# A change to a kernel

A Trainium2 kernel in raw Bass. Each change is traced through the code before it is run; then its result is given, and at the end why.

## The inputs

From the reference program:

~~~python
D_MODEL = 1024
BATCH = 1
SEQ = 256
DEPTH = 1
HEAD_DIM = 64
N_NSA_HEADS = 8
N_NSA_KV = 2
NSA_REP = N_NSA_HEADS // N_NSA_KV
N_FOX_HEADS = 4
N_SB_HEADS = 4
D_NSA = N_NSA_HEADS * HEAD_DIM
D_FOX = N_FOX_HEADS * HEAD_DIM
D_SB = N_SB_HEADS * HEAD_DIM
D_MIX = D_NSA + D_FOX + D_SB
N_NSA_BRANCH = 3
CMP_LEN = 32
CMP_STRIDE = 16
CMP_HIDDEN = 128
SEL_LEN = 64
SEL_TOPK = 16
WINDOW = 512
Q_BLOCK = 128
N_EXPERTS = 32
TOP_K = 4
D_EXPERT = D_MODEL
SWIGLU_LIMIT = 7.0
SWIGLU_ALPHA = 1.702
MOE_BLOCK = 256
DEEPNORM_ALPHA = (2 * DEPTH) ** 0.25
DEEPNORM_BETA = (8 * DEPTH) ** -0.25
LN_EPS = 1e-5
RMS_EPS = 1e-6
NEG_INF = -1e30
FORGET_BIAS_INIT = 3.0
COL_NSA_Q = D_NSA
COL_NSA_KV = N_NSA_BRANCH * 2 * N_NSA_KV * HEAD_DIM
COL_NSA_GATE = N_NSA_BRANCH * N_NSA_HEADS
COL_FOX_QKV = 3 * D_FOX
COL_FOX_F = N_FOX_HEADS
COL_SB_QKV = 3 * D_SB
OFF_NSA_KV = COL_NSA_Q
OFF_NSA_GATE = OFF_NSA_KV + COL_NSA_KV
OFF_FOX_QKV = OFF_NSA_GATE + COL_NSA_GATE
F32 = jnp.float32
~~~

The reference program's inputs, by name, type and shape:

~~~text
x: float32 [1, 256, 1024]
w_in: float32 [1, 1024, 2844]
b_in: float32 [1, 2844]
cmp_pos_k: float32 [1, 32, 64]
cmp_pos_v: float32 [1, 32, 64]
cmp_w1_k: float32 [1, 2048, 128]
cmp_w2_k: float32 [1, 128, 64]
cmp_w1_v: float32 [1, 2048, 128]
cmp_w2_v: float32 [1, 128, 64]
g_out: float32 [1, 1024]
w_out: float32 [1, 1024, 1024]
ln1_g: float32 [1, 1024]
ln1_b: float32 [1, 1024]
router_w: float32 [1, 1024, 32]
router_b: float32 [1, 32]
w_gate_up: float32 [1, 32, 1024, 2048]
b_gate_up: float32 [1, 32, 2048]
w_down: float32 [1, 32, 1024, 1024]
b_down: float32 [1, 32, 1024]
ln2_g: float32 [1, 1024]
ln2_b: float32 [1, 1024]
~~~

## The kernel

This version passes the check below. Parts that the changes do not touch are left out, as marked.

~~~python
from contextlib import ExitStack
import concourse.bass as bass
from concourse import mybir
ALU = mybir.AluOpType
ACT = mybir.ActivationFunctionType
AX = mybir.AxisListType
F32 = mybir.dt.float32
BF16 = mybir.dt.bfloat16
U32 = mybir.dt.uint32
I32 = mybir.dt.int32
P = 128
TOKENS = 256
TB = TOKENS // P
D = 1024
KT = D // P
DH = 64
CMP_LEN, CMP_STRIDE, CMP_BLOCKS = 32, 16, 16
N_EXPERTS = 32
TOP_K = 4
PAIRS = N_EXPERTS // 2
IN_ORDER = 3
# ... lines 22 to 24 left out
EXPERTS_PADDED = N_EXPERTS + 2
GU_CHUNKS = 4
DN_CHUNKS = 4
assert KT == 2 * GU_CHUNKS == 2 * DN_CHUNKS
ALPHA = 2.0 ** 0.25
# ... lines 30 to 33 left out
NOT_ROUTED = -4096.0
# ... lines 35 to 42 left out
def hybrid_layer(nc, x, w_in, b_in, pos_k, pos_v, w1_k, w2_k, w1_v, w2_v, g_out, w_out, ln1_g, ln1_b,
                 router_w, router_b, w_gu, b_gu, w_dn, b_dn, ln2_g, ln2_b, out):
    with ExitStack() as ctx:
        def sb(name, cols, dt=F32):
            return ctx.enter_context(nc.sbuf_tensor(name, [P, cols], dt))
# ... lines 48 to 69 left out
            def take(cols, **shape):
                a = region[:, at[0]:at[0] + cols]
                at[0] += cols
                if shape:
                    names = " ".join(shape)
                    a = a.rearrange(f"p ({names}) -> p {names}", **shape)
                return a
            return take
        X = sb("X", TB * D)
        x_sb = X[:, :].rearrange("p (b d) -> p b d", b=TB)
# ... lines 80 to 83 left out
        take = carver(S2[:, :])
        x1T = take(KT * TOKENS, k=KT, t=TOKENS)
# ... lines 86 to 89 left out
        rw = take(KT * N_EXPERTS, k=KT, e=N_EXPERTS)
        take = carver(S2[:, KT * TOKENS:])
# ... lines 92 to 94 left out
        take = carver(S2[:, :])
# ... lines 96 to 99 left out
        actT = take(512, c=4, s=P)
        ysb = take(1024, n=2, d=512)
# ... lines 102 to 109 left out
        CT = take(TB * P, b=TB, t=P)
        oh = take(TB * P, b=TB, s=P)
        sel = take(2 * SLOTS, e=2, s=SLOTS)
# ... lines 113 to 123 stand in the diff
        pidx = take(SLOTS)
        posm = take(EXPERTS_PADDED * TB, e=EXPERTS_PADDED, b=TB)
        wts = take(EXPERTS_PADDED * TB, e=EXPERTS_PADDED, b=TB)
        lg = take(TB * N_EXPERTS, b=TB, e=N_EXPERTS)
        msk = take(TB * N_EXPERTS, b=TB, e=N_EXPERTS)
# ... lines 129 to 131 left out
        rb = take(N_EXPERTS)
# ... lines 133 to 136 left out
        curx = take(2)
        xw = take(2)
        ecnt = take(2)
# ... lines 140 to 145 stand in the diff
        take = carver(reg_b)
        QUARTER = GU // GU_CHUNKS
        qn = take(4 * TOKENS, r=4, t=TOKENS)
# ... lines 149 to 153 left out
        take = carver(reg_b[:, QUARTER:])
# ... lines 155 to 164 left out
        take = carver(reg_b[:, QUARTER:QUARTER + 4096])
# ... lines 166 to 168 left out
        take = carver(reg_b[:, QUARTER + 4096:QUARTER + 4096 + 4 * 288])
# ... lines 170 to 172 left out
        take = carver(reg_b[:, kv2_at:QUARTER])
# ... lines 174 to 177 left out
        take = carver(S2[:, 5888:])
# ... lines 179 to 187 left out
        take = carver(reg_a[:, 0:GU // 2])
# ... lines 189 to 192 left out
        sp = [take(768) for _ in range(2)]
# ... lines 194 to 199 left out
        lgT = S2[:, 6400:6656].rearrange("p (b t) -> p b t", b=TB)
        take = take_b
# ... lines 202 to 217 left out
        PB = [ctx.enter_context(nc.psum_tensor(f"PB{i}", [P, 512], F32)) for i in range(8)]
# ... lines 219 to 227 left out
        s_gul = [[sem(f"s_gul{e}{c}") for c in range(GU_CHUNKS)] for e in range(2)]
        s_dnl = [[sem(f"s_dnl{e}{c}") for c in range(DN_CHUNKS)] for e in range(2)]
# ... lines 230 to 254 left out
        NU = len(units)
        NSA = 8
        op_order = [(0, b, h) for b in range(TB) for h in range(2)] + \
# ... lines 258 to 263 stand in the diff
        def need(eng, what):
            n, v = ready[what]
            eng.wait_ge(s[n], v)
        def chain(eng, name):
            n = [0]
            def link(ins):
                n[0] += 1
                ins.then_inc(s[name], 1)
                eng.wait_ge(s[name], n[0])
            return link
        @block.sync
        def _(sp_):
            sp = sp_
            sp.dma_start(x_sb, x[0].rearrange("(b p) d -> p b d", p=P)).then_inc(s["x_in"], 16)
# ... lines 278 to 288 left out
            def load_gu(i, par, c):
                kk = KT // GU_CHUNKS
                src = gu_v[2 * i + par] if isinstance(i, int) else gu_v[bass.ds(2 * i + par, 1)].rearrange("e p h m n -> (e p) h m n")
                sp.dma_start(gu_slot[par][:, kk * c:kk * c + kk, :], src[:, c // 2, 2 * (c % 2):2 * (c % 2) + 2, :]).then_inc(s_gul[par][c], 16)
# ... lines 293 to 296 left out
            def count_extra_blocks(e):
                n = sp.value_load(nx[0:1, e:e + 1] if isinstance(e, int) else nx[0:1, bass.ds(e, 1)], min_val=0, max_val=MAX_EXTRA)
                sp.reg_add(xcount, xcount, n)
# ... lines 300 to 313 left out
            for t, src in ((lng, ln1_g), (lnb, ln1_b)):
                sp.dma_start(t, src[0:1, :].broadcast_to([P, D])).then_inc(s["ln_ld"], 16)
# ... lines 316 to 332 left out
            sp.wait_ge(s["nx_ok"], 1)
            def next_gu(i, par):
                for c in range(GU_CHUNKS):
                    xc = use_by_extra_blocks(c)
                    sp.wait_ge(s["guc"], i * (2 * GU_CHUNKS) + (par * GU_CHUNKS + c + 1))
                    sp.wait_ge(s["xguc"], xc)
                    load_gu(i + 1, par, c)
            def next_dn(i, par):
                for c in range(DN_CHUNKS):
                    xc = use_by_extra_blocks(c)
                    sp.wait_ge(s["dn_used"], i * (2 * DN_CHUNKS) + (par * DN_CHUNKS + c + 1))
                    sp.wait_ge(s["xdnc"], xc)
                    load_dn(i + par, 1 - par, c)
            with sp.Fori(0, PAIRS - 1 - IN_ORDER) as i:
                for par in range(2):
# ... lines 348 to 358 stand in the diff
            sp.wait_ge(s["xguc"], use_by_extra_blocks(GU_CHUNKS - 1))
            for t, src in ((fg, ln2_g), (fb, ln2_b)):
                sp.dma_start(t, src[0:1, :].broadcast_to([P, D])).then_inc(s["ln2_ld"], 16)
# ... lines 362 to 367 left out
        @block.gpsimd
        def _(pool):
            link = chain(pool, "p_self")
# ... lines 371 to 376 stand in the diff
                        pattern=[[-1, P]], channel_multiplier=1))
            sel_op(out=causal[:, P:384], in_=causal[:, P:384], compare_op=ALU.is_ge, fill=MASKED, base=P,
                   pattern=[[-1, 256]], channel_multiplier=1).then_inc(s["tables"], 1)
            pool.iota(dist[:, 0:P], [[1, P]], base=0, channel_multiplier=-1,
                      allow_small_or_imprecise_dtypes=True).then_inc(s["tables"], 1)
            pool.iota(dist[:, P:384], [[1, 256]], base=-P, channel_multiplier=-1,
# ... lines 383 to 386 left out
            sel_op(out=le_ones[:, 0:P], in_=le_ones[:, 0:P], compare_op=ALU.is_ge, fill=0.0, base=0,
                   pattern=[[1, P]], channel_multiplier=-1).then_inc(s["tables"], 1)
            link(pool.memset(neg_ge, -1.0))
            sel_op(out=neg_ge, in_=neg_ge, compare_op=ALU.is_ge, fill=0.0, base=0,
                   pattern=[[-1, P]], channel_multiplier=1).then_inc(s["tables"], 1)
# ... lines 392 to 394 left out
            pool.tensor_scalar(pidx[32:64, :], pidx[32:64, :], -32.0, None, ALU.add).then_inc(s["tables"], 1)
            pool.wait_ge(s["tables"], 7)
            link(pool.memset(avail, 1.0))
            sel_op(out=avail[:, 0:1], in_=avail[:, 0:1], compare_op=ALU.is_ge, fill=0.0, base=-(CMP_LEN - 1),
                   pattern=[[0, 1]], channel_multiplier=1).then_inc(s["tables"], 1)
# ... lines 400 to 402 left out
            sel_op(out=before[:, 0:P], in_=before[:, 0:P], compare_op=ALU.is_ge, fill=0.0, base=-1,
                   pattern=[[1, P]], channel_multiplier=-1).then_inc(s["tables"], 1)
# ... lines 405 to 407 left out
            link(sel_op(out=vmask, in_=vmask, compare_op=ALU.is_ge, fill=0.0, base=0, pattern=[[-16, 8]],
                        channel_multiplier=1))
            sel_op(out=vmask, in_=vmask, compare_op=ALU.is_ge, fill=0.0, base=15, pattern=[[16, 8]],
                   channel_multiplier=-1).then_inc(s["masks"], 1)
            pool.memset(kcz, 0.0).then_inc(s["masks"], 1)
            link(pool.memset(cm, 0.0))
            sel_op(out=cm, in_=cm, compare_op=ALU.is_ge, fill=MASKED, base=-(CMP_LEN - 1),
                   pattern=[[P, TB], [-CMP_STRIDE, 16]], channel_multiplier=1).then_inc(s["masks"], 1)
            pool.wait_ge(s["proj"], NL)
            for t, base, fill in ((strict_add, 0.0, MASKED), (strict_01, 1.0, 0.0)):
                link(pool.memset(t, base))
                link(sel_op(out=first_keys(t), in_=first_keys(t), compare_op=ALU.is_ge, fill=fill, base=-1,
                            pattern=[[0, 2], [1, 256]], channel_multiplier=-1))
                sel_op(out=last_keys(t), in_=last_keys(t), compare_op=ALU.is_ge, fill=fill, base=-1,
                       pattern=[[0, 2], [1, P]], channel_multiplier=-1).then_inc(s["masks"], 1)
            for j in range(2):
# ... lines 424 to 426 left out
                pool.tensor_tensor(zm[j], zc[j], strict_add, ALU.add).then_inc(s["zmk"], 1)
# ... lines 428 to 440 left out
        def _(act):
# ... lines 442 to 482 left out
            act.activation(gs, gs, ACT.Exp, scale=-1.0).then_inc(s["g_exp"], 1)
# ... lines 484 to 486 left out
            act.activation(PcT, PB[4][:, 0:256], ACT.Copy).then_inc(s["csc"], 1)
# ... lines 488 to 496 left out
            def pta(u):
# ... lines 498 to 500 left out
                act.activation(PT[u % 2][:, 0:384], PB[4][:, 0:384], ACT.Copy).then_inc(s["pta"], 1)
            def squares(i):
                kind, r = o_order[i]
                last = {"nsa": 2 * r + 2, "fox": 9 + r, "sb": NU + 1 + r}[kind]
                act.wait_ge(s["pv"], last)
                ps = PB[6 + i % 2][:, 0:256]
                g = {"nsa": 0, "fox": 1, "sb": 2}[kind]
                first = r == 0
# ... lines 509 to 511 left out
                act.activation(oT[:, i, :], ps, ACT.Copy, scale=cols[:, G_OUT_COL + i:G_OUT_COL + i + 1]).then_inc(s["oscaled"], 1)
            for t in range(NSA + 3):
                if t < NSA:
                    exps(t)
                if t == 1:
                    act.wait_ge(s["pct"], 1)
                    act.activation(PcT, PB[5][:, 0:256], ACT.Copy).then_inc(s["pct_sb"], 1)
# ... lines 519 to 531 left out
            act.activation(y[:, 1, :], x_sb[:, 1, :], ACT.Copy, scale=ALPHA).then_inc(s["xa"], 1)
# ... lines 533 to 552 left out
            act.dma_start(bgu[32:32 + N_EXPERTS, 0:D], b_gu[0][:, D:2 * D]).then_inc(s["bgu_ld"], 16)
            for b in range(TB):
                for h in range(2):
                    act.wait_ge(s["x1t"], 2 * b + h + 1)
                    act.activation(x1T[:, 4 * h:4 * h + 4, P * b:P * b + P],
# ... lines 558 to 564 stand in the diff
                act.dma_start(ysb[32 * r:32 * r + 32, h, :], b_dn[0][:, 512 * h:512 * h + 512]).then_inc(s["bdn_ld"], 16)
            for b in range(TB):
                act.wait_ge(s["ract"], b + 1)
                act.activation(lg[:, b, :], lg[:, b, :], ACT.Exp).then_inc(s["rsum"], 1)
            def slots_to_sbuf(h, bank, n):
                act.wait_ge(s["ga"], n)
                act.activation(xg[:, 4 * h:4 * h + 4, :].rearrange("p k s -> p (k s)"), PB[bank][:, :], ACT.Copy)\
# ... lines 572 to 576 left out
            def extra_slots():
# ... lines 578 to 580 left out
                act.activation(xrows, PB[4][:, 0:256], ACT.Copy).then_inc(s["xgs"], 1)
                act.wait_ge(s["xgt"], xc)
                act.activation(yx[:, 0:KT * XSLOTS], PB[4][:, 256:512], ACT.Copy).then_inc(s["xxg"], 1)
# ... lines 584 to 594 left out
            def extra_outputs():
                act.wait_ge(s["xdnc"], act.snap(act.snap(xcount, min_val=0, max_val=96) * 4 + DN_CHUNKS, min_val=1, max_val=4 * 97))
                act.activation(yx, PB[6][:, :], ACT.Copy).then_inc(s["xyd"], 1)
# ... lines 598 to 600 left out
            def act_columns(bank, n):
                act.wait_ge(s["at"], n)
                act.activation(actT[:, :, :].rearrange("p c s -> p (c s)"), PB[bank][:, :], ACT.Copy)\
                   .then_inc(s["actT"], 1)
            def combine_weights(n):
                act.wait_ge(s["ct"], n)
                act.wait_ge(s["comb"], n)
                act.activation(CT[:, :, :].rearrange("p b t -> p (b t)"), PB[6][:, 0:256], ACT.Copy)\
                   .then_inc(s["ct_sb"], 1)
            def expert_output(e, n):
                act.wait_ge(s["dn_used"], n * DN_CHUNKS)
                act.activation(ysb[64 * e:64 * e + 64, 1, :], PB[7][64:128, :], ACT.Copy).then_inc(s["ysb_ok"], 1)
            def extra_blocks(t):
                n = act.value_load(nx[0:1, t:t + 1] if isinstance(t, int) else nx[0:1, bass.ds(t, 1)], min_val=0,
                                   max_val=MAX_EXTRA)
                with act.If(n > 0):
                    with act.Fori(0, n):
                        extra_slots()
                        extra_sigmoid()
                        extra_act_copy()
# ... lines 621 to 634 stand in the diff
                act_columns(5, 2 * i + 2)
                slots_to_sbuf(1, 4, 2 * i + 4)
                expert_output(1, 2 * i + 2)
                sigmoid(2 * i + 3)
# ... lines 639 to 658 stand in the diff
            def every_fourth(a, m):
                return a.rearrange("p (q m) -> p m q", m=4)[:, m, :]
            def mm(o, l, r, start, stop):
                return mm_(o, l, r, start=start, stop=stop, skip_group_check=True)
            pe.wait_ge(s["cst"], 1)
            for n in (4, 4, 1):
                mm(PB[7][:, 0:P * n], ident, ident.unsqueeze(1).broadcast_to([P, n, P]), True, True)
            pe.wait_ge(s["x_in"], 16)
            for b4 in range(4):
                for k in (2 * b4, 2 * b4 + 1):
                    for b in range(TB):
                        ins = tr(PB[b4][:, (k % 2) * 256 + P * b:(k % 2) * 256 + P * b + P],
                                 x_sb[:, b, P * k:P * k + P], ident)
                ins.then_inc(s["xt_ps"], 1)
            pe.wait_ge(s["rows_ld"], 16 * 8)
            tr(PB[7][:, 0:N_ROWS], rows[0:N_ROWS, :], ident[0:N_ROWS, 0:N_ROWS]).then_inc(s["rows_ps"], 1)
            pe.wait_ge(s["xt_sb"], 4)
# ... lines 676 to 681 stand in the diff
                grp = fdict[base][2] if base in fdict else toks[base][3]
                pe.wait_ge(s_win[grp], 16)
                if n >= NL:
# ... lines 685 to 688 left out
                for k in range(KT):
                    if base in fdict:
                        c = fdict[base][1]
# ... lines 692 to 747 left out
            def transposes(u):
                pe.wait_ge(s["scaled"], u + 1)
                l = L[u % 3]
                for h in range(2):
# ... lines 752 to 759 left out
                    tr(PB[4 + h][:, 256:384], l[:, 384 + 256 * h:512 + 256 * h], ident).then_inc(s["pts"], 1)
            def values(u):
# ... lines 762 to 768 left out
                for h in range(2):
# ... lines 770 to 772 left out
                    first = kind == "fox" or (kind == "sel" and r % 2 == 0)
# ... lines 774 to 846 left out
            def out_project(n):
# ... lines 848 to 850 left out
                if n >= 6:
                    pe.wait_ge(s["ymix"], n - 4)
# ... lines 853 to 882 left out
            pe.wait_ge(s["ymix"], 1)
# ... lines 884 to 892 left out
            out_project(5)
            group_squares(2)
            for n in range(6, 12):
# ... lines 896 to 908 stand in the diff
                        if k < 2:
                            ins.then_inc(s[("xguc", "xdnc")[k]], 1)
                    ins.then_inc(s["x1t"], 1)
                if b == 0:
                    pe.wait_ge(s["ymix"], 11)
                stay_busy(PB[3], 1)
                for k in range(KT):
# ... lines 916 to 935 stand in the diff
                        ins = mm(PB[bank][:, P * k:P * k + P], x_sb[:, b, P * (4 * h + k):P * (4 * h + k) + P],
                                 oh[:, b, :], k == 0 and b == 0, b == TB - 1)
                if k == 3:
                    ins.then_inc(s["ga"], 1)
            def combine(parts=range(4)):
                for n in parts:
                    b, h = n // 2, n % 2
                    ins = mm(acc(b, h)[:, :], CT[:, b, :], ysb[:, h, :], False, False)
                if n == 3:
                    ins.then_inc(s["comb"], 1)
            def gate_up_chunk(c, e):
                for k in range(2 * c, 2 * c + 2):
                    for n in range(4):
                        ins = mm(PB[4 + n // 2][64 * (n % 2):64 * (n % 2) + 64, :], xg[:, k, 64 * e:64 * e + 64],
                                 gu_slot[e][:, k, 512 * n:512 * n + 512], k == 0, False)
                return ins
# ... lines 952 to 957 left out
            def gate_up_bias(e):
                for n in range(4):
                    r = 32 * (n // 2)
                    ins = mm(PB[4 + n // 2][64 * (n % 2):64 * (n % 2) + 64, :], sel[r:r + 32, e, :],
                             bgu[r:r + 32, 512 * (n % 2):512 * (n % 2) + 512], False, True)
                return ins
# ... lines 964 to 968 left out
            def gate_up(e, loaded, n):
                for c in range(GU_CHUNKS):
                    pe.wait_ge(s_gul[e][c], 16 * loaded)
                    gate_up_chunk(c, e).then_inc(s["guc"], 1)
                pe.wait_ge(s["oht"], n)
                gate_up_bias(e).then_inc(s["gu"], 1)
            def down_chunk(c):
                for k in range(2 * c, 2 * c + 2):
                    for h in range(2):
                        ins = mm(PB[7][64 * h:64 * h + 64, :], actT[:, k % 4, 64 * (k // 4):64 * (k // 4) + 64],
                                 dn_slot[:, k, 512 * h:512 * h + 512], k == 0, k == KT - 1)
                return ins
            def extra_down_chunk(c):
                for k in range(2 * c, 2 * c + 2):
                    for h in range(2):
                        r = 64 * h + 32 * (k % 2)
# ... lines 985 to 998 stand in the diff
                    ins = tr(PB[5][:, P * c:P * c + P], every_fourth(act_sb, c), ident)
                ins.then_inc(s["at"], 1)
            def weight_transposes():
                for b in range(TB):
                    ins = tr(PB[6][:, P * b:P * b + P], ohw[:, b, :], ident)
                ins.then_inc(s["ct"], 1)
            pe.wait_ge(s["ohs"], 1)
            gather(0, 6)
            gather(1, 7)
# ... lines 1008 to 1020 stand in the diff
            def extra_gather():
                pe.reg_add(xcount, xcount, 1)
                xc = pe.snap(xcount, min_val=1, max_val=96)
                pe.wait_ge(s["xoh"], xc)
                for b in range(TB):
                    for q in range(4):
                        ins = mm(PB[4][32 * q:32 * q + 32, 0:256], ohx[:, b, :], x_sb[:, b, 256 * q:256 * q + 256],
# ... lines 1028 to 1043 left out
            def extra_combine():
                xc = pe.snap(xcount, min_val=1, max_val=96)
                pe.wait_ge(s["xyd"], xc)
                for b in range(TB):
                    for h in range(2):
                        mm(acc(b, h)[:, :], CTx[64 * h:64 * h + 64, b, :], yx[64 * h:64 * h + 64, :], False, False)
            def extra_blocks(e, loaded, t, activated, slots_copied, outputs_copied):
                count = pe.value_load(nx[0:1, t:t + 1] if isinstance(t, int) else nx[0:1, bass.ds(t, 1)], min_val=0,
                                      max_val=MAX_EXTRA)
                with pe.If(count > 0):
                    with pe.Fori(0, count):
                        pe.wait_ge(s["act"], activated)
                        pe.wait_ge(s["xg_ok"], slots_copied)
                        extra_gather()
                        for c in range(GU_CHUNKS):
# ... lines 1059 to 1066 stand in the diff
                        pe.wait_ge(s["xactT"], xc)
                        for c in range(DN_CHUNKS):
                            pe.wait_ge(s_dnl[e][c], 16 * loaded)
# ... lines 1070 to 1087 stand in the diff
                gather(0, 6)
                extra_blocks(1, i + 1, 2 * i + 1, 2 * i + 2, 2 * i + 3, 2 * i + 1)
                act_transposes(2 * i + 2)
                gather(1, 4)
                down(1, i + 1, 2 * i + 2)
# ... lines 1093 to 1139 stand in the diff
            link = chain(dve, "v_self")
            ts, tt, stt, cp = dve.tensor_scalar, dve.tensor_tensor, dve.scalar_tensor_tensor, dve.tensor_copy
            dve.wait_ge(s["tables"], 3)
            dve.wait_ge(s["cst"], 1)
            link(tt(fold2, ident[:, 0:64], ident[:, 64:128], ALU.add))
            tt(fold, fold2[:, 0:32], fold2[:, 32:64], ALU.add).then_inc(s["foldok"], 1)
            for r in range(4):
                for g in range(2):
                    stt(alibi[:, 2 * r + g, :], dist, slope(4 * g + r), causal, ALU.mult, ALU.add)
            for b in (0, 2):
                dve.wait_ge(s["xt_ps"], b + 1)
                cp(xT[:, 2 * b:2 * b + 2, :].rearrange("p k t -> p (k t)"), PB[b][:, :]).then_inc(s["xt_sb"], 1)
            dve.wait_ge(s["rows_ps"], 1)
            cp(cols, PB[7][:, 0:N_ROWS]).then_inc(s["kvp_ok"], 1)
# ... lines 1154 to 1156 left out
            def evict(n):
# ... lines 1158 to 1162 left out
                base = name.split(".")[0]
# ... lines 1164 to 1186 left out
            ts(gs, V[:, :, V_GATE:V_GATE + 24], -80.0, None, ALU.max).then_inc(s["g_in"], 1)
            dve.wait_ge(s["hid"], 1)
            cp(hx, PB[4][:, 0:P]).then_inc(s["hid"], 1)
# ... lines 1190 to 1202 left out
            tt(hu, h2, ha, ALU.mult).then_inc(s["hid_dve"], 1)
# ... lines 1204 to 1214 left out
            tt(VCZ, PB[7][:, 0:DH].unsqueeze(1).broadcast_to([P, 8, DH]),
               vmask.unsqueeze(2).broadcast_to([P, 8, DH]), ALU.mult).then_inc(s["kcv_sb"], 1)
# ... lines 1217 to 1221 left out
            tt(Lc3, Lc3, cmx.unsqueeze(2).broadcast_to([P, 16, 16]), ALU.subtract).then_inc(s["cexp_in"], 1)
            evict(11)
            def compressed_probabilities():
# ... lines 1225 to 1232 left out
                tt(Lc3, Lc3, csm.unsqueeze(2).broadcast_to([P, 16, 16]), ALU.mult).then_inc(s["pc"], 1)
            def ttr(u):
# ... lines 1235 to 1247 left out
                ts(nmx[u % 3], m, -1.0, None, ALU.mult).then_inc(s["ttr"], 1)
            def scale(u):
# ... lines 1250 to 1266 left out
            def add_square(i):
                kind, r = o_order[i]
                if r > 0:
                    dve.wait_ge(s["oscaled"], i + 1)
                    a = ssq[:, {"nsa": 0, "fox": 1, "sb": 2}[kind], :]
                    tt(a, a, sq, ALU.add).then_inc(s["ssq_acc"], 1)
                    dve.wait_ge(s["ssq_acc"], sum(1 for _, q in o_order[:i + 1] if q > 0))
            for t in range(NSA + 3):
# ... lines 1275 to 1286 left out
                if t == 7:
                    dve.wait_ge(s["lf_act"], 1)
                    stt(lf, V[:, :, V_F:V_F + 4], 0.0, lt, ALU.min, ALU.subtract).then_inc(s["logf"], 1)
                    dve.wait_ge(s["logf"], 1)
                    for b in range(TB):
                        cp(lfb[:, b, :, :], lf[:, b, :].unsqueeze(2).broadcast_to([P, 4, P])).then_inc(s["logf"], 1)
                if t == NSA + 1:
                    dve.wait_ge(s["clq"], 1)
                    cp(ncq.rearrange("p b h -> p (b h)"), PB[3][:, 0:8]).then_inc(s["clq_sb"], 1)
# ... lines 1296 to 1304 left out
            def copy_sb_scores(j):
                dve.wait_ge(s["zs"], j + 1)
                cp(zc[j][:, 0:384], PB[0][:, 0:384])
                cp(zc[j][:, 384:768], PB[1][:, 0:384]).then_inc(s["zcp"], 1)
            def softplus(j):
# ... lines 1310 to 1312 left out
                tt(sp[j], sp[j], strict_01, ALU.mult).then_inc(s["spm"], 1)
# ... lines 1314 to 1333 left out
            def mean_square(g):
                dve.wait_ge(s["ssqm"], 2 * g + 2)
                ts(rms[:, 2 * g:2 * g + 2], PB[0][:, 2 * g:2 * g + 2], 1.0 / (512, 256, 256)[g], RMS_EPS, ALU.mult,
                   ALU.add).then_inc(s["rms_in"], 1)
            def add_mixed(n):
# ... lines 1339 to 1341 left out
                if n > 0:
                    dve.wait_ge(s["ymix"], n)
                yh = y[:, b, 512 * h:512 * h + 512]
                stt(yh, PB[op_bank[n]][:, :], rms[:, 2 * g + b:2 * g + b + 1], yh, ALU.mult, ALU.add)\
                    .then_inc(s["ymix"], 1)
            mean_square(0)
            dve.wait_ge(s["xa"], 1)
# ... lines 1349 to 1364 left out
            def norm(v, b, n, g, bt, dst, loaded, place=lambda a: a, view=lambda a: a):
                o = 24 + 4 * b
                link(dve.bn_aggr(st[:, o:o + 2], st[:, 12 * b:12 * b + 12]))
                ts(st[:, o + 1:o + 2], st[:, o + 1:o + 2], LN_EPS, None, ALU.add).then_inc(s["lnstat"], 1)
                dve.wait_ge(s[loaded], 48 if loaded == "ln_ld" else 32)
# ... lines 1370 to 1374 left out
                for h in range(2):
                    c = slice(512 * h, 512 * h + 512)
                    yield stt(place(dst[:, b, c]), view(v[:, b, c]), st[:, o + 2:o + 3], view(bt[:, c]), ALU.mult, ALU.add)
            for b in range(TB):
                for n in ((6,), (8, 9, 10))[b]:
                    add_mixed(n)
                dve.wait_ge(s["ymix"], (7, 11)[b])
                link(half_stats(y, b, 0))
                add_mixed((7, 11)[b])
                dve.wait_ge(s["ymix"], (8, 12)[b])
                link(half_stats(y, b, 1))
                for ins in norm(y, b, b + 1, lng, lnb, x_sb, "ln_ld", by_rows, in_order):
# ... lines 1387 to 1393 stand in the diff
                link(tt(oh4[:, b, :, :], iota_s[:, 0:N_EXPERTS].unsqueeze(2).broadcast_to([P, N_EXPERTS, 4]),
                        idx4f[:, 4 * b:4 * b + 4].unsqueeze(1).broadcast_to([P, N_EXPERTS, 4]), ALU.is_equal))
                dve.tensor_reduce(msk[:, b, :], oh4[:, b, :, :], AX.X, ALU.add).then_inc(s["route"], 1)
                ts(lg[:, b, :], lg[:, b, :], m8[:, b, 0:1], None, ALU.subtract).then_inc(s["ract"], 1)
            dve.wait_ge(s["x1ok"], 2 * TB)
# ... lines 1399 to 1417 stand in the diff
                dst = nx[:, 0:N_EXPERTS] if j == MAX_EXTRA - 1 else n_sum[j % 2]
                ins = stt(dst, count, float(SLOTS + XSLOTS * j), n_sum[(j - 1) % 2], ALU.is_gt, ALU.add)
                if j < MAX_EXTRA - 1:
                    link(ins)
            ins.then_inc(s["nx_ok"], 1)
            for b in range(TB):
                dve.wait_ge(s["rsum"], b + 1)
                link(dve.tensor_tensor_reduce(lg[:, b, :], lg[:, b, :], msk[:, b, :], 1.0, 0.0, ALU.mult, ALU.add,
# ... lines 1426 to 1433 left out
            def one_hots(step):
# ... lines 1435 to 1440 left out
                ins.then_inc(s["ohs"], 1)
            def expert_rows(e):
                ts(sel[:, e, :], pidx, ecnt[:, e:e + 1], None, ALU.is_equal).then_inc(s["oht"], 1)
            def next_expert_rows(e, n):
                ts(ecnt[:, e:e + 1], ecnt[:, e:e + 1], 2.0, None, ALU.add).then_inc(s["cse"], 1)
# ... lines 1446 to 1454 left out
            def activations(gate, up, rows, a, g_ok, clip, sig, done, count):
                g, u, a = gt[0:rows, :], ut[0:rows, :], a[0:rows, :]
                ts(g, gate, LIMIT, None, ALU.min).then_inc(s[g_ok], 1)
                ts(u, up, LIMIT, -LIMIT, ALU.min, ALU.max).then_inc(s[clip], 1)
                dve.wait_ge(s[clip], count)
                dve.wait_ge(s[sig], count)
                stt(a, u, 1.0, a, ALU.add, ALU.mult).then_inc(s[done], 1)
# ... lines 1462 to 1465 left out
            def extra_one_hots():
# ... lines 1467 to 1471 left out
                ts(curx, curx, -float(XSLOTS), None, ALU.add).then_inc(s["xcur"], 1)
# ... lines 1473 to 1485 left out
            def expert_activations(n):
                dve.wait_ge(s["gu"], n)
                activations(PB[4][:, :], PB[5][:, :], P, act_sb, "g_ok", "clip", "sig", "act", n)
            def expert_output(e, n):
                dve.wait_ge(s["dn_used"], n * DN_CHUNKS)
                cp(ysb[64 * e:64 * e + 64, 0, :], PB[7][0:64, :]).then_inc(s["ysb_dv"], 1)
# ... lines 1492 to 1494 left out
            def first_extra_slots(t):
                at = (lambda a: a[:, t:t + 1, :]) if isinstance(t, int) else (lambda a: a[:, bass.ds(t, 1), :])
                n = extra_count(t)
                with dve.If(n > 0):
                    ts(curx, at(posm).rearrange("p e b -> p (e b)"), -float(SLOTS - XSLOTS), None, ALU.add)
                    cp(xw, at(wts).rearrange("p e b -> p (e b)")).then_inc(s["xin"], 1)
# ... lines 1501 to 1503 left out
            def extra_blocks(t, activations_done):
                n = extra_count(t)
                with dve.If(n > 0):
                    extra_activations(activations_done)
                dve.nop()
                with dve.If(n > 1):
                    with dve.Fori(1, n):
                        extra_one_hots()
                        extra_activations(activations_done)
                dve.nop()
            def next_one_hots(i):
                cp(curp, posm[:, 2:4, :].rearrange("p e b -> p (e b)") if isinstance(i, int) else
                   posm[:, bass.ds(2 * i + 2, 2), :].rearrange("p e b -> p (e b)"))
                cp(curw, wts[:, 2:4, :].rearrange("p e b -> p (e b)") if isinstance(i, int) else
                   wts[:, bass.ds(2 * i + 2, 2), :].rearrange("p e b -> p (e b)")).then_inc(s["cur"], 1)
                dve.wait_ge(s["cur"], i + 1)
                dve.wait_ge(s["ct"], i + 1)
                dve.wait_ge(s["ga"], 2 * i + 2)
                one_hots(1)
            first_extra_slots(0)
# ... lines 1524 to 1531 stand in the diff
                extra_blocks(2 * i + 1, 2 * i + 2)
                expert_output(1, 2 * i + 2)
                first_extra_slots(2 * i + 2)
                expert_activations(2 * i + 3)
# ... lines 1536 to 1553 stand in the diff
                    dve.wait_ge(s["comb"], PAIRS + 1 + 2 * b + h)
                    ins = dve.bn_stats(st[:, 12 * b + 6 * h:12 * b + 6 * h + 6], PB[2 * b + h][:, :])
                link(ins)
                link(dve.bn_aggr(st[:, o:o + 2], st[:, 12 * b:12 * b + 12]))
                ts(st[:, o + 1:o + 2], st[:, o + 1:o + 2], LN_EPS, None, ALU.add).then_inc(s["lnstat"], 1)
            dve.wait_ge(s["ln2_ld"], 32)
            for b in range(TB):
# ... lines 1561 to 1566 left out
                for h in range(2):
                    c = slice(512 * h, 512 * h + 512)
                    stt(yf[:, b, c], yf[:, b, c], st[:, o + 2:o + 3], fb[:, c], ALU.mult, ALU.add).then_inc(s["fout"], 1)
# ... lines 1570 to 1590 left out
~~~

## The check

Each version is built for the chip and then run in the instruction-level simulator with its race detector on. The run must end, and the outputs must be finite and agree with the reference within bounds. A version can fail by a data race, a semaphore race, a deadlock, NaN or inf, wrong values, a read of memory that it has not written, or a refusal by the build. The simulator fills memory that was never written with NaN and refuses most reads of bytes that still belong to an earlier tile. The race detector takes semaphore waits and drains, with what follows from them, as order. Queue order serves between TensorE's matmuls and transposes, except in the row-tile case below; on another engine it does not order a compute instruction's write after an earlier compute instruction's read, whatever the distance. It also counts as data races, when nothing orders them, two engines on one PSUM bank and 32-partition quadrant, reads included; two matmuls from different row tiles of one tiling mode into one bank and quadrant; and two Pool instructions in which different Q7 cores both read or both write the same 16 partitions, the cores being counted from each operand's start partition. A wait on an engine's compute instruction covers its earlier compute instructions. Most reads of SBUF or PSUM bytes last written under another tensor's name are refused, padding included.

## Change 1, to the kernel above

~~~diff
--- before.py
+++ after.py
@@ -113,11 +113,9 @@
         yf = S2[:, 0:TB * D].rearrange("p (b d) -> p b d", b=TB)
         take = carver(reg_a)
         fg, fb = take(D), take(D)
-        x_plain = take(TB * D, b=TB, d=D)
-        y_last = take(512)
-        CT_last = take(TB * P, b=TB, t=P)
-        ohw_last = take(TB * P, b=TB, s=P)
-        K = sb("K", 1202)
+        y_30, y_31 = take(512), take(512)
+        CT_swap = take(TB * P, b=TB, t=P)
+        K = sb("K", 1330)
         take = carver(K[:, :])
         ident = take(P)
         iota_s = take(SLOTS)
@@ -140,6 +138,7 @@
         row1 = take(16)
         before = take(2 * P)
         fold = take(N_EXPERTS)
+        ident_alpha = take(P)
         idx8 = sb("idx8", TB * 8, U32)
         nx = sb("nx", EXPERTS_PADDED, I32)
         idx4f = sb("idx4f", TB * 4)
@@ -258,6 +257,7 @@
                    [(g, b, h) for b in range(TB) for g in (1, 2) for h in range(2)]
         op_bank = [7] + [1 + n % 5 for n in range(len(op_order) - 1)]
         x1t_bank = lambda b, h: (6, 4)[b] + h
+        router_bank = (6, 4)
         op_k = ((0, 1, 2, 3), (4, 5), (6, 7))
         o_order = [("nsa", r) for r in range(4)] + [("fox", 0), ("fox", 1), ("sb", 0), ("sb", 1)]
         o_index = {k: i for i, k in enumerate(o_order)}
@@ -348,11 +348,18 @@
                     count_extra_blocks(2 * i + par)
                     next_gu(i, par)
                     next_dn(i, par)
-            with sp.Fori(PAIRS - 1 - IN_ORDER, PAIRS - 1) as i:
+            with sp.Fori(PAIRS - 1 - IN_ORDER, PAIRS - 2) as i:
                 for par in range(2):
                     count_extra_blocks(2 * i + par)
                     next_dn(i, par)
                     next_gu(i, par)
+            last = PAIRS - 2
+            count_extra_blocks(2 * last)
+            next_dn(last, 0)
+            next_gu(last, 0)
+            count_extra_blocks(2 * last + 1)
+            next_gu(last, 1)
+            next_dn(last, 1)
             count_extra_blocks(N_EXPERTS - 2)
             next_dn(PAIRS - 1, 0)
             sp.wait_ge(s["guc"], (N_EXPERTS - 1) * GU_CHUNKS)
@@ -371,6 +378,9 @@
             sel_op = pool.affine_select
             link(pool.memset(ident, 0.0))
             sel_op(out=ident, in_=ident, compare_op=ALU.not_equal, fill=1.0, base=0, pattern=[[-1, P]],
+                   channel_multiplier=1).then_inc(s["cst"], 1)
+            link(pool.memset(ident_alpha, 0.0))
+            sel_op(out=ident_alpha, in_=ident_alpha, compare_op=ALU.not_equal, fill=ALPHA, base=0, pattern=[[-1, P]],
                    channel_multiplier=1).then_inc(s["cst"], 1)
             link(pool.memset(causal, 0.0))
             link(sel_op(out=causal[:, 0:P], in_=causal[:, 0:P], compare_op=ALU.is_ge, fill=MASKED, base=0,
@@ -558,7 +568,7 @@
                                    PB[x1t_bank(b, h)][:, :].rearrange("p (k t) -> p k t", k=4), ACT.Copy)\
                        .then_inc(s["x1tsb"], 1)
                 act.wait_ge(s["lgp"], b + 1)
-                act.activation(lgT[:, b, :], PB[b][:, 0:P], ACT.Copy).then_inc(s["lgc"], 1)
+                act.activation(lgT[:, b, :], PB[router_bank[b]][:, 0:P], ACT.Copy).then_inc(s["lgc"], 1)
             act.wait_ge(s["x1ok"], 2 * TB)
             for r in range(4):
                 h = r % 2
@@ -621,14 +631,14 @@
                         extra_outputs()
                 act.nop()
             act.wait_ge(s["wt_ps"], 1)
-            act.activation(CT[:, 0, :], PB[1][:, 0:P], ACT.Copy).then_inc(s["ysb_ok"], 1)
+            act.activation(CT[:, 0, :], PB[7][:, 0:P], ACT.Copy).then_inc(s["ysb_ok"], 1)
             sigmoid(1)
             act.wait_ge(s["nx_ok"], 1)
             extra_blocks(0)
             act_columns(5, 1)
             combine_weights(1)
-            expert_output(0, 1)
             with act.Fori(0, PAIRS - 1) as i:
+                expert_output(0, 2 * i + 1)
                 sigmoid(2 * i + 2)
                 slots_to_sbuf(0, 6, 2 * i + 3)
                 extra_blocks(2 * i + 1)
@@ -639,20 +649,17 @@
                 extra_blocks(2 * i + 2)
                 act_columns(5, 2 * i + 3)
                 combine_weights(i + 2)
-                expert_output(0, 2 * i + 3)
-            for b in range(TB):
-                for h in range(2):
-                    c = slice(512 * h, 512 * h + 512)
-                    act.activation(x_plain[:, b, c].rearrange("p (q m) -> p q m", q=P),
-                                   x_sb[:, b, c].rearrange("p (m q) -> p q m", q=P), ACT.Copy, scale=ALPHA)\
-                       .then_inc(s["xa"], 1)
-            act.wait_ge(s["ct"], PAIRS + 1)
-            act.activation(CT_last[:, :, :].rearrange("p b t -> p (b t)"), PB[6][:, 0:256], ACT.Copy).then_inc(s["ct_sb"], 1)
+            act.wait_ge(s["ct_sb"], PAIRS)
+            for e in range(2):
+                act.activation(CT_swap[64 - 64 * e:128 - 64 * e, :, :], CT[64 * e:64 * e + 64, :, :], ACT.Copy)\
+                   .then_inc(s["ct_sb"], 1)
             sigmoid(N_EXPERTS)
+            act.wait_ge(s["dn_used"], (N_EXPERTS - 1) * DN_CHUNKS)
+            act.activation(y_30[64:128, :], PB[7][64:128, :], ACT.Copy).then_inc(s["ysb_ok"], 1)
             act_columns(5, N_EXPERTS)
             extra_blocks(N_EXPERTS - 1)
             act.wait_ge(s["dn_used"], N_EXPERTS * DN_CHUNKS)
-            act.activation(y_last[64:128, :], PB[7][64:128, :], ACT.Copy).then_inc(s["ysb_ok"], 1)
+            act.activation(y_31[64:128, :], PB[7][64:128, :], ACT.Copy).then_inc(s["ysb_ok"], 1)
         @block.tensor
         def _(pe):
             mm_, tr = pe.matmul, pe.transpose
@@ -676,6 +683,10 @@
             def stay_busy(bank, n):
                 for _ in range(n):
                     mm(bank[:, 0:2 * P], ident, before, True, True)
+            acc = lambda b, h: PB[2 * b + h]
+            def residual(b, h):
+                mm(acc(b, h)[:, :].rearrange("p (q m) -> p q m", m=4), ident_alpha,
+                   x_sb[:, b, 512 * h:512 * h + 512].rearrange("p (m q) -> p q m", m=4), True, False)
             def project(n):
                 name = outputs[n]
                 base = name.split(".")[0]
@@ -896,13 +907,15 @@
                 out_project(n)
             pe.wait_ge(s["ln_ld"], 48)
             pe.wait_ge(s["foldok"], 1)
+            pe.wait_ge(s["cst"], 2)
             for b in range(TB):
                 if b == 1:
-                    stay_busy(PB[3], 5)
+                    pe.wait_ge(s["ymix"], 12)
+                    residual(0, 0)
+                    residual(0, 1)
+                    stay_busy(PB[3], 1)
                 for h in range(2):
                     pe.wait_ge(s["x1ok"], 2 * b + h + 1)
-                    if b == 1 and h == 0:
-                        pe.wait_ge(s["ymix"], 12)
                     for k in range(4):
                         ins = tr(PB[x1t_bank(b, h)][:, P * k:P * k + P],
                                  x_sb[:, b, P * (4 * h + k):P * (4 * h + k) + P], ident)
@@ -916,20 +929,19 @@
                     if k % 4 == 0:
                         pe.wait_ge(s["x1tsb"], 2 * b + k // 4 + 1)
                     q = 32 * (k % 4)
-                    ins = mm(PB[b][q:q + 32, 0:P], rw[:, k, :], x1T[:, k, P * b:P * b + P], k < 4, k >= 4)
+                    ins = mm(PB[router_bank[b]][q:q + 32, 0:P], rw[:, k, :], x1T[:, k, P * b:P * b + P], k < 4, k >= 4)
                 ins.then_inc(s["lgp"], 1)
                 pe.wait_ge(s["lgc"], b + 1)
-                mm(PB[b][:, 256:256 + N_EXPERTS], lgT[:, b, :], fold, True, True).then_inc(s["lgt"], 1)
+                mm(PB[router_bank[b]][:, 256:256 + N_EXPERTS], lgT[:, b, :], fold, True, True).then_inc(s["lgt"], 1)
             pe.wait_ge(s["route"], 1)
-            mm(PB[2][:, 0:32], before[:, 0:P], msk[:, 0, :], True, False)
-            mm(PB[2][:, 32:64], before[:, P:256], msk[:, 0, :], False, False)
-            mm(PB[2][:, 64:96], before[:, P:256], msk[:, 0, :], False, False)
-            stay_busy(PB[3], 2)
+            mm(PB[5][:, 0:32], before[:, 0:P], msk[:, 0, :], True, False)
+            mm(PB[5][:, 32:64], before[:, P:256], msk[:, 0, :], False, False)
+            mm(PB[5][:, 64:96], before[:, P:256], msk[:, 0, :], False, False)
+            residual(1, 0)
             pe.wait_ge(s["route"], 2)
-            mm(PB[2][:, 32:64], before[:, 0:P], msk[:, 1, :], False, False)
-            mm(PB[2][:, 64:96], before[:, P:256], msk[:, 1, :], False, True).then_inc(s["cntp"], 1)
-            stay_busy(PB[3], 2)
-            acc = lambda b, h: PB[2 * b + h]
+            mm(PB[5][:, 32:64], before[:, 0:P], msk[:, 1, :], False, False)
+            mm(PB[5][:, 64:96], before[:, P:256], msk[:, 1, :], False, True).then_inc(s["cntp"], 1)
+            residual(1, 1)
             def gather(h, bank, parts=range(4)):
                 for k in parts:
                     for b in range(TB):
@@ -985,14 +997,18 @@
                         ins = mm(PB[6][r:r + 32, :], actTx[:, k % 4, 32 * (k // 4):32 * (k // 4) + 32],
                                  dn_slot[:, k, 512 * h:512 * h + 512], k < 2, k >= KT - 2)
                 return ins
-            def down(e, loaded, n, first=False):
+            def outputs_of_30(b):
+                for h in range(2):
+                    mm(acc(b, h)[:, :], (CT, CT_swap)[h][64 * h:64 * h + 64, b, :], y_30[64 * h:64 * h + 64, :], False, False)
+            def down(e, loaded, n):
                 pe.wait_ge(s["actT"], n)
-                if not first:
-                    pe.wait_ge(s["ysb_ok"], n)
-                    pe.wait_ge(s["ysb_dv"], n - 1)
+                pe.wait_ge(s["ysb_ok"], n)
+                pe.wait_ge(s["ysb_dv"], n)
                 for c in range(DN_CHUNKS):
                     pe.wait_ge(s_dnl[e][c], 16 * loaded)
                     down_chunk(c).then_inc(s["dn_used"], 1)
+                    if isinstance(n, int) and n == N_EXPERTS and c < TB:
+                        outputs_of_30(c)
             def act_transposes(n):
                 pe.wait_ge(s["act"], n)
                 for c in range(4):
@@ -1008,13 +1024,12 @@
             def expert_weight_transposes():
                 pe.wait_ge(s["wts_ok"], 1)
                 for r in range(4):
-                    ins = mm(PB[1][32 * r:32 * r + 32, 0:P], lg[:, r // 2, :], ident, True, True)
+                    ins = mm(PB[7][32 * r:32 * r + 32, 0:P], lg[:, r // 2, :], ident, True, True)
                 ins.then_inc(s["wt_ps"], 1)
             def expert_biases():
-                pe.wait_ge(s["nx_ok"], 1)
                 for r in range(4):
                     b, h = r // 2, r % 2
-                    ins = mm(acc(b, h)[:, :], CT[32 * r:32 * r + 32, 0, :], ysb[32 * r:32 * r + 32, h, :], True, False)
+                    ins = mm(acc(b, h)[:, :], CT[32 * r:32 * r + 32, 0, :], ysb[32 * r:32 * r + 32, h, :], False, False)
                 ins.then_inc(s["comb"], 1)
             xcount = pe.alloc_register("pe_extra_blocks")
             pe.reg_mov(xcount, 0)
@@ -1059,8 +1074,7 @@
                             extra_gate_up_chunk(c, e).then_inc(s["xguc"], 1)
                         extra_gate_up_bias(e).then_inc(s["xgu"], 1)
                         pe.wait_ge(s["ysb_ok"], outputs_copied + 1)
-                        if not (isinstance(outputs_copied, int) and outputs_copied == 0):
-                            pe.wait_ge(s["ysb_dv"], outputs_copied)
+                        pe.wait_ge(s["ysb_dv"], outputs_copied + 1)
                         extra_act_transposes()
                         xc = pe.snap(xcount, min_val=1, max_val=96)
                         pe.wait_ge(s["xctd"], xc)
@@ -1070,18 +1084,19 @@
                             extra_down_chunk(c).then_inc(s["xdnc"], 1)
                         extra_combine()
                 pe.nop()
-            expert_weight_transposes()
             pe.wait_ge(s["xg_ok"], 2)
             pe.wait_ge(s["bgu_ld"], 32)
+            pe.wait_ge(s["nx_ok"], 1)
             gate_up(0, 1, 1)
+            expert_weight_transposes()
             pe.wait_ge(s["ysb_ok"], 1)
             pe.wait_ge(s["bdn_ld"], 64)
             expert_biases()
             extra_blocks(0, 1, 0, 1, 2, 0)
             act_transposes(1)
             weight_transposes()
-            down(0, 1, 1, first=True)
             with pe.Fori(0, PAIRS - 1) as i:
+                down(0, i + 1, 2 * i + 1)
                 gate_up(1, i + 1, 2 * i + 2)
                 pe.wait_ge(s["ohs"], i + 2)
                 pe.wait_ge(s["ct_sb"], i + 1)
@@ -1093,47 +1108,24 @@
                 pe.wait_ge(s["xg_ok"], 2 * i + 4)
                 gate_up(0, i + 2, 2 * i + 3)
                 pe.wait_ge(s["ysb_ok"], 2 * i + 3)
-                pe.wait_ge(s["ysb_dv"], 2 * i + 2)
+                pe.wait_ge(s["ysb_dv"], 2 * i + 3)
                 combine(range(3))
                 extra_blocks(0, i + 2, 2 * i + 2, 2 * i + 3, 2 * i + 4, 2 * i + 2)
                 act_transposes(2 * i + 3)
                 weight_transposes()
                 combine(range(3, 4))
-                down(0, i + 2, 2 * i + 3)
-            def outputs_of_30(b):
-                for h in range(2):
-                    mm(acc(b, h)[:, :], CT[0:64, b, :], ysb[0:64, h, :], False, False)
-            def last_weight_transposes():
-                pe.wait_ge(s["ohs"], PAIRS + 2)
-                pe.wait_ge(s["ct_sb"], PAIRS)
-                for b in range(TB):
-                    ins = tr(PB[6][:, P * b:P * b + P], ohw_last[:, b, :], ident)
-                ins.then_inc(s["ct"], 1)
-            for c in range(GU_CHUNKS):
-                pe.wait_ge(s_gul[1][c], 16 * PAIRS)
-                gate_up_chunk(c, 1).then_inc(s["guc"], 1)
-                if c == 0:
-                    pe.wait_ge(s["ysb_ok"], N_EXPERTS)
-                    pe.wait_ge(s["ysb_dv"], N_EXPERTS - 1)
-                if c < 2:
-                    outputs_of_30(c)
-                if c == 2:
-                    last_weight_transposes()
-            pe.wait_ge(s["oht"], N_EXPERTS)
-            gate_up_bias(1).then_inc(s["gu"], 1)
-            pe.wait_ge(s["xa"], 1 + 2 * TB)
+            pe.wait_ge(s["actT"], N_EXPERTS - 1)
+            gate_up(1, PAIRS, N_EXPERTS)
+            down(0, PAIRS, N_EXPERTS - 1)
+            act_transposes(N_EXPERTS)
+            extra_blocks(1, PAIRS, N_EXPERTS - 1, N_EXPERTS, 2 * PAIRS, N_EXPERTS - 1)
+            pe.wait_ge(s["ct_sb"], PAIRS + 2)
+            down(1, PAIRS, N_EXPERTS)
+            pe.wait_ge(s["ysb_ok"], N_EXPERTS + 1)
+            pe.wait_ge(s["ysb_dv"], N_EXPERTS + 1)
             for b in range(TB):
                 for h in range(2):
-                    mm(acc(b, h)[:, :], ident, x_plain[:, b, 512 * h:512 * h + 512], False, False)
-            pe.wait_ge(s["ct_sb"], PAIRS + 1)
-            act_transposes(N_EXPERTS)
-            extra_blocks(1, PAIRS, N_EXPERTS - 1, N_EXPERTS, 2 * PAIRS, N_EXPERTS - 1)
-            down(1, PAIRS, N_EXPERTS)
-            pe.wait_ge(s["ysb_ok"], N_EXPERTS + 1)
-            pe.wait_ge(s["ysb_dv"], N_EXPERTS)
-            for b in range(TB):
-                for h in range(2):
-                    mm(acc(b, h)[:, :], CT_last[64 * h:64 * h + 64, b, :], y_last[64 * h:64 * h + 64, :], False, True)\
+                    mm(acc(b, h)[:, :], (CT_swap, CT)[h][64 * h:64 * h + 64, b, :], y_31[64 * h:64 * h + 64, :], False, True)\
                         .then_inc(s["comb"], 1)
         @block.vector
         def _(dve):
@@ -1387,7 +1379,7 @@
                     ins.then_inc(s["x1ok"], 1)
             def route(b):
                 dve.wait_ge(s["lgt"], b + 1)
-                link(tt(lg[:, b, :], PB[b][:, 256:256 + N_EXPERTS], rb, ALU.add))
+                link(tt(lg[:, b, :], PB[router_bank[b]][:, 256:256 + N_EXPERTS], rb, ALU.add))
                 link(dve.max(m8[:, b, :], lg[:, b, :]))
                 link(dve.max_index(idx8[:, 8 * b:8 * b + 8], m8[:, b, :], lg[:, b, :]))
                 link(cp(idx4f[:, 4 * b:4 * b + 4], idx8[:, 8 * b:8 * b + 4]))
@@ -1399,19 +1391,19 @@
             route(0)
             dve.memset(posm[:, N_EXPERTS:, :], NOT_ROUTED)
             dve.memset(wts[:, N_EXPERTS:, :], 0.0)
-            dve.memset(ecnt[:, 0:1], 0.0)
+            dve.memset(ecnt[:, 0:1], 0.0).then_inc(s["ysb_dv"], 1)
             link(dve.memset(ecnt[:, 1:2], 1.0))
             route(1)
             dve.wait_ge(s["cntp"], 1)
             dve.wait_ge(s["route"], 2)
             pm = posm[:, 0:N_EXPERTS, :].rearrange("p e b -> p b e")
-            link(stt(pm, PB[2][:, 0:2 * N_EXPERTS].rearrange("p (b e) -> p b e", b=TB), -NOT_ROUTED, msk, ALU.add, ALU.mult))
+            link(stt(pm, PB[5][:, 0:2 * N_EXPERTS].rearrange("p (b e) -> p b e", b=TB), -NOT_ROUTED, msk, ALU.add, ALU.mult))
             ts(pm, pm, NOT_ROUTED, None, ALU.add).then_inc(s["routed"], 1)
             dve.wait_ge(s["routed"], 1)
             tt(oh.rearrange("p b (e s) -> p b e s", e=2), iota_s.unsqueeze(1).unsqueeze(1).broadcast_to([P, TB, 2, SLOTS]),
                posm[:, 0:2, :].rearrange("p e b -> p b e").unsqueeze(3).broadcast_to([P, TB, 2, SLOTS]), ALU.is_equal)\
                 .then_inc(s["ohs"], 1)
-            count = PB[2][:, 64:96]
+            count = PB[5][:, 64:96]
             n_sum = [oh4[:, 0, 8 * j:8 * j + 8, :].rearrange("p e k -> p (e k)") for j in range(2)]
             link(ts(n_sum[0], count, float(SLOTS), None, ALU.is_gt))
             for j in range(1, MAX_EXTRA):
@@ -1524,8 +1516,8 @@
             expert_activations(1)
             extra_blocks(0, 1)
             next_one_hots(0)
-            expert_output(0, 1)
             with dve.Fori(0, PAIRS - 1) as i:
+                expert_output(0, 2 * i + 1)
                 first_extra_slots(2 * i + 1)
                 expert_activations(2 * i + 2)
                 next_expert_rows(0, 2 * i + 1)
@@ -1536,18 +1528,14 @@
                 next_expert_rows(1, 2 * i + 2)
                 extra_blocks(2 * i + 2, 2 * i + 3)
                 next_one_hots(i + 1)
-                expert_output(0, 2 * i + 3)
             t = N_EXPERTS - 1
-            for b in range(TB):
-                for j in range(2):
-                    ins = ts(ohw_last[:, b, 64 * j:64 * j + 64], iota_s, posm[:, t, b:b + 1], wts[:, t, b:b + 1], ALU.is_equal,
-                             ALU.mult)
-            ins.then_inc(s["ohs"], 1)
             first_extra_slots(t)
             expert_activations(N_EXPERTS)
+            dve.wait_ge(s["dn_used"], (N_EXPERTS - 1) * DN_CHUNKS)
+            cp(y_30[0:64, :], PB[7][0:64, :]).then_inc(s["ysb_dv"], 1)
             extra_blocks(t, N_EXPERTS)
             dve.wait_ge(s["dn_used"], N_EXPERTS * DN_CHUNKS)
-            cp(y_last[0:64, :], PB[7][0:64, :]).then_inc(s["ysb_dv"], 1)
+            cp(y_31[0:64, :], PB[7][0:64, :]).then_inc(s["ysb_dv"], 1)
             for b in range(TB):
                 o = 24 + 4 * b
                 for h in range(2):
~~~

### Trace

**Step 1. The diff in order.**
- `reg_a` carving: `x_plain`, `y_last`, `CT_last`, `ohw_last` go. `y_30`, `y_31`, `CT_swap` come. `K` grows 1202 to 1330 for `ident_alpha`.
- `router_bank = (6, 4)`.
- Sync: pair 14 is peeled, and its second half loads gu before dn.
- Pool: builds `ident_alpha`; `cst` reaches 2.
- ScalarE: router copy bank, CT copy from PB7, `expert_output(0, ...)` at loop top, new tail.
- TensorE: `residual` into PB0..PB3, router in PB6/PB4, counts in PB5, weight transposes in PB7, biases with start False, `down` waits, new tail.
- VectorE: banks, an added `ysb_dv` increment, loop top, new tail.

**Step 2. Space and carving.** `ident_alpha` takes 128 columns and `K` grows by 128, which is 512 bytes per partition. In `reg_a`, fg and fb end at 2048, `y_31` at 3072 and `CT_swap` at 3328, a smaller footprint than before.

**Step 3. ident_alpha.** `link(pool.memset(ident_alpha, 0.0))` waits for the fill, then the select increments `cst`. TensorE has `pe.wait_ge(s["cst"], 2)` before either residual. Both increments come from Pool, with a linked wait between them, so the threshold of 1 is met by the first only.

**Step 4. Are PB0..PB3 free for residual?** `op_bank` gives n=1..11 the banks 1,2,3,4,5,1,2,3,4,5,1. `ymix` 12 therefore covers every read of PB1..PB5. The mean-square reads of PB0 precede the mixed additions they scale. `residual(0, .)` follows that wait; the b=0 trip already waited `x1ok` 2. `residual(1, .)` follows `x1ok` 4. The later `stay_busy(PB[3], 1)` calls all precede `residual(1, 1)`, and the two with count 2 were removed. No printed start=True matmul touches PB0..PB3 afterwards.

**Step 5. Values of residual.** Output position 4q+m receives ALPHA times `x_sb` column 128m+q. The removed `x_plain` stored exactly that mapping, and identity was its stationary operand. The residual writes all four quadrants and all 512 columns, so every written bit is set. `expert_biases` with False then adds, as the PSUM page of the Trainium skill states for set bits.

**Step 6. Router banks.** b=0: PB6 was read by the ScalarE copy of half 0, covered by `x1tsb` 1 at k=0. b=1: PB4 is covered by `x1tsb` 3. The second router product waits `lgc`. VectorE reads PB6 columns 256..287 in `route(0)`; `gather(0, 6)` waits `ohs` 1, issued after both routes and after `routed`. Closed.

**Step 7. Counts in PB5.** ScalarE's read of PB5 is covered by `x1tsb` 4 at k=4, b=1. The first count matmul clears the bank, and the others find clear bits or add. VectorE reads `count` through the last `stt`, which increments `nx_ok`. Does `gate_up(0, 1, 1)` overwrite PB5 too early? `pe.wait_ge(s["nx_ok"], 1)` now stands before it, and covers `route(1)`'s read of PB4 too.

**Step 8. PB7 for the weight transposes.** `gather(1, 7)` used PB7; `xg_ok` 2 is waited first. ScalarE copies PB7 after `wt_ps` and increments `ysb_ok` to 1; `down(0, 1, 1)` waits it. The initial `slots_to_sbuf` calls are left out; none stands in the printed region after the `wt_ps` wait, so no cycle is visible.

**Step 9. ysb counters by hand.** `ysb_ok`: 1 from CT. Trip i raises it to 2i+2, then 2i+3; after i=14 it is 31. Then `y_30` gives 32 and `y_31` gives 33. `ysb_dv` starts with the `ecnt` memset at 1 and follows the same numbers. Waits: first down 1 and 1; trip 0 down(1) 2 and 2; trip 7 down(0) n=15 needs 15, reached at the end of trip 6; last loop combine 31 and 31. Extras need `outputs_copied + 1`: 1, 2i+2, 2i+3, and 32 at the end. All are reachable, and each counter has one incrementing engine.

**Step 10. Does the reordered tail deadlock?** TensorE waits `actT` 31, given by `act_columns(5, 31)` in trip 14. `gate_up(1, PAIRS, 32)` needs `oht` 2+30=32 and gu loads. Sync's `next_gu(14, 1)` waits `guc` 117..120, from trip 14's `gate_up(1)`. `down(0, 16, 31)` needs `load_dn(15, 0)`, which waits `dn_used` 117..120, from trip 14's `down(1)`. Then `dn_used` 124 releases both `y_30` copies. ScalarE reaches its copy after `sigmoid(32)`, and VectorE after activations 32; both need only `gu` 32, already issued before that down. `load_dn(15, 1)` waits 121..124. No cycle.

**Step 11. PB4/PB5 before the last gate_up.** `act` 31 was waited by `act_transposes(31)`, and `actT` 31 covers ScalarE's PB5 read. `act_sb` is rewritten only after `gu` 32, later than the transposes that read it. `actT` is rewritten after `at` 32, which follows `down(0)`. Holds.

**Step 12. CT_swap.** `combine_weights(16)` leaves pair 15 in CT: rows 0..63 expert 30, rows 64..127 expert 31. e=0 writes `CT_swap[64:128]` from `CT[0:64]`; e=1 the reverse. `outputs_of_30` multiplies `CT[0:64]` by `y_30[0:64]` for h=0, and `CT_swap[64:128]` by `y_30[64:128]` for h=1. For 31 it is `CT_swap[0:64]` and `CT[64:128]`. All four are the right expert. `ct_sb` reaches 18, matching `PAIRS + 2`.

**Step 13. Row tiles.** Bank acc(b,0) gets 64-row products only from rows 0..63, and acc(b,1) only from rows 64..127; `extra_combine` uses the same split. Residuals and combines use 128 rows. Biases use 32-row tiles, one per bank. None of these banks gets two row tiles of one mode.

**Step 14. Are the reg_a bytes free?** `CT_swap` is written after `ct` 16, which follows `gate_up(0, 16, 31)` and expert 30's extras on TensorE. `y_30` is later still. Those gate_up matmuls waited for the last gu load, so its DMA is ordered as well. The fg/fb loads take other columns. PB7 is overwritten by `down(1, 16, 32)` only after both counters reach 32, and ScalarE and VectorE read different quadrants of it.

**Step 15. Final counts.** `comb` is 1 after biases, 16 after the loop, then 17..20, matching VectorE's `PAIRS + 1 + 2 * b + h`. The removed `ct`, `ohs` and `xa` increments lose their waits in the same hunks. `next_one_hots(15)` needs `ct` 16 and `ga` 32; both occur.

**Step 16. Forecast.** No fault is found. The riskiest new access is writing `CT_swap` and `y_30` over gate/up weights; `combine_weights`' wait on `ct` and the `dn_used` 124 wait close it. The early residual in PB0..PB3 is closed by `ymix` 12. What remains uncertain is later use of `lg` or of these banks in omitted lines. A pass is expected.

Verdict before the run: it passes the check (chance of passing: 86 in 100).

### Result

The version passed the check. It also gave the right result on a Trainium2 chip.

## Why change 1 passed

A near version failed with a data race:

~~~text
PsumBankConflict: PSUM bank conflict (core 0): Activation READ(PB5) and the earlier PE WRITE(PB5) both use PSUM bank 5, partitions 0-31, and nothing orders them: the earlier instruction is PE instruction #2780 and engine Activation is only synchronized with PE instructions through #2770.
Prior Instruction I-2818 :  PE Matmult out=[dt.float32@PB5_set:[[512, 64], [1, 512]]] in=[dt.float32@WB_set+3072:[[40960, 128], [1, 512]], dt.float32@S2_set+192:[[6656, 128], [1, 64]]] start_tensor_calc=False stop_tensor_calc=False tile_size=(128, 64) tile_position=(0, 0) 
[cut]
~~~

From that version to this one:

~~~diff
--- before.py
+++ after.py
@@ -1115,4 +1115,5 @@
                 weight_transposes()
                 combine(range(3, 4))
+            pe.wait_ge(s["actT"], N_EXPERTS - 1)
             gate_up(1, PAIRS, N_EXPERTS)
             down(0, PAIRS, N_EXPERTS - 1)
~~~

The place most easily broken is PB5 after the loop. In trip 14, `act_transposes(2 * i + 3)` fills PB5 for expert 30, and ScalarE copies it in `act_columns(5, 2 * i + 3)`, which raises `actT` to 31. Inside the loop `down(0, i + 1, 2 * i + 1)` runs before `gate_up(1, ...)`, and its `pe.wait_ge(s["actT"], n)` orders that copy before PB5 is overwritten. The new tail reverses the two: `gate_up(1, PAIRS, N_EXPERTS)` comes before `down(0, PAIRS, N_EXPERTS - 1)`. The wait inside `down` is then too late. `pe.wait_ge(s["actT"], N_EXPERTS - 1)` supplies it first.

The near version lacks only that line. Its message names an Activation read of PB5 against a PE matmul writing PB5, on partitions 0-31. The matmul's offsets, 192 in S2 and 3072 in WB, fit k = 1, n = 2, e = 1 in `gate_up_chunk`; the read is likely `act_columns(5, 31)`. Earlier `act` waits cover VectorE's inputs, not this later ScalarE copy.

The deciding rule is that two engines on one bank and quadrant must be ordered, reads included. The message applies it, and the Trainium skill's PSUM page calls the overlap a hardware error. The passing version ran correctly on the chip; the near version on a chip is not run.

The trace in hindsight. Step 11 decided it: "`actT` 31 covers ScalarE's PB5 read" is exactly the order whose absence fails. Step 10 is false in "both need only `gu` 32": VectorE's `activations` also waits on `clip` and on ScalarE's `sig`, each to 32. There is still no cycle, since these come before the copies. Step 15 is false in "in the same hunks": each removed `ct`, `ohs` and `xa` wait stands in another engine's hunk than its increment, though both go in this diff. Step 16 ranks `CT_swap` and `y_30` as riskiest, although the near run shows the PB5 wait to be decisive.

Step 8 notes left-out slot copies. Step 10's `oht` increments and Step 14's placement of `reg_a` under the gate/up weights also rest on left-out lines. The pass settles Step 16's doubt about `lg` and the banks for the simulator; the chip run shows a correct result there.

To carry over. When a peeled last trip swaps two calls that share an order through one call's internal wait, check that the wait still stands before the first overwrite of the PSUM bank another engine reads.
